# A change to a kernel

A Trainium2 kernel in raw Bass. Each change is traced through the code before it is run; then its result is given, and at the end why.

## The inputs

From the reference program:

~~~python
D_MODEL = 1024
BATCH = 1
SEQ = 1024
DEPTH = 1
GRID_W = 64
CTX_LEN = 256
D_RNN = D_MODEL
LRU_BLOCKS = 8
LRU_BLOCK_W = D_RNN // LRU_BLOCKS
LRU_CONV_W = 4
LRU_CONV_LEFT = 2
LRU_C = 8.0
NA_HEADS = 16
HEAD_DIM = 64
D_ATT = NA_HEADS * HEAD_DIM
NA_ROWS = 8
NA_COLS = 16
ROPE_BASE = 10000.0
D_FF = ((8 * D_MODEL // 3 + 127) // 128) * 128
FFN_CONV_W = 3
FFN_CONV_LEFT = 1
N_MOD = 6
EPS = 1e-6
NEG_INF = -1e30
IN_SPLITS = (D_RNN, D_RNN + D_ATT, D_RNN + 2 * D_ATT, 2 * D_RNN + 2 * D_ATT, 2 * D_RNN + 3 * D_ATT, 2 * D_RNN + 3 * D_ATT + D_MODEL)
IN_COLS = 2 * D_RNN + 3 * D_ATT + 2 * D_MODEL
CTX_KV_COLS = D_RNN + 2 * D_ATT
kernel_name = 'hybrid_rglru_natten_dit_block'
_drawn_inputs = setup_inputs
def setup_inputs(seed: int = 0) -> dict:
    key = jax.random.key(seed)
    ks = jax.random.split(key, 32)
    L = DEPTH
    def nrm(k, shape, scale):
        return jax.random.normal(k, shape, jnp.float32) * scale
    a0 = jax.random.uniform(ks[15], (L, 2, D_RNN), jnp.float32, 0.9, 0.999)
    return {
        'x': nrm(ks[0], (BATCH, SEQ, D_MODEL), 1.0),
        'c': nrm(ks[1], (BATCH, D_MODEL), 1.0),
        'ctx': nrm(ks[2], (BATCH, CTX_LEN, D_MODEL), 1.0),
        'c_ctx': nrm(ks[3], (D_MODEL,), 1.0),
        'w_mod': nrm(ks[4], (L, D_MODEL, N_MOD * D_MODEL), 0.5 * D_MODEL ** -0.5),
        'b_mod': nrm(ks[5], (L, N_MOD * D_MODEL), 0.02),
        'norm_mix_g': 1.0 + nrm(ks[6], (L, D_MODEL), 0.02),
        'norm_ffn_g': 1.0 + nrm(ks[7], (L, D_MODEL), 0.02),
        'w_in': nrm(ks[8], (L, D_MODEL, IN_COLS), D_MODEL ** -0.5),
        'lru_conv_w': nrm(ks[9], (L, LRU_CONV_W, D_RNN), LRU_CONV_W ** -0.5),
        'lru_conv_b': nrm(ks[10], (L, D_RNN), 0.02),
        'lru_wa': nrm(ks[11], (L, 2, LRU_BLOCKS, LRU_BLOCK_W, LRU_BLOCK_W), LRU_BLOCK_W ** -0.5),
        'lru_ba': nrm(ks[12], (L, 2, D_RNN), 0.02),
        'lru_wx': nrm(ks[13], (L, 2, LRU_BLOCKS, LRU_BLOCK_W, LRU_BLOCK_W), LRU_BLOCK_W ** -0.5),
        'lru_bx': nrm(ks[14], (L, 2, D_RNN), 0.02),
        'lru_lambda': jnp.log(a0) - jnp.log1p(-a0),
        'q_norm_g': 1.0 + nrm(ks[16], (L, HEAD_DIM), 0.02),
        'k_norm_g': 1.0 + nrm(ks[17], (L, HEAD_DIM), 0.02),
        'na_rpb': nrm(ks[18], (L, NA_HEADS, 2 * NA_ROWS - 1, 2 * NA_COLS - 1), 0.1),
        'w_rnn_out': nrm(ks[19], (L, D_RNN, D_MODEL), D_RNN ** -0.5),
        'w_na_out': nrm(ks[20], (L, D_ATT, D_MODEL), D_ATT ** -0.5),
        'w_out': nrm(ks[21], (L, D_MODEL, D_MODEL), D_MODEL ** -0.5),
        'w_up': nrm(ks[22], (L, D_MODEL, 2 * D_FF), D_MODEL ** -0.5),
        'ffn_conv_w': nrm(ks[23], (L, FFN_CONV_W, 2 * D_FF), FFN_CONV_W ** -0.5),
        'ffn_conv_b': nrm(ks[24], (L, 2 * D_FF), 0.02),
        'w_down': nrm(ks[25], (L, D_FF, D_MODEL), D_FF ** -0.5),
    }
def setup_inputs(seed=0):
    import zlib
    import numpy as np
    out = dict(_drawn_inputs(seed))
    spreads = {}
    factors = {'ctx': 4.167,
     'norm_mix_g': 8.0,
     'norm_ffn_g': 8.0,
     'lru_conv_b': 5.432,
     'lru_ba': 8.0,
     'lru_bx': 8.0,
     'q_norm_g': 8.0,
     'k_norm_g': 8.0,
     'na_rpb': 39.143,
     'ffn_conv_b': 8.0}
    for name, (base, spread) in spreads.items():
        noise = np.random.default_rng([zlib.crc32(name.encode()), seed]).standard_normal(out[name].shape)
        drawn = base * np.exp(spread * noise) if base else spread * noise
        out[name] = __import__('jax').numpy.asarray(drawn.astype(out[name].dtype))
    for name, factor in factors.items():
        out[name] = (out[name] * factor).astype(out[name].dtype)
    return out
~~~

## The kernel

This version passes the check below. Parts that the changes do not touch are left out, as marked.

~~~python
from contextlib import ExitStack
import numpy as np
import concourse.bass as bass
from concourse import mybir
F32 = mybir.dt.float32
F32R = mybir.dt.float32r
ALU = mybir.AluOpType
ACT = mybir.ActivationFunctionType
AX_X = mybir.AxisListType.X
P = 128
D = 1024
KC = D // P
T = 1024
C = 256
N = C + T
# ... lines 16 to 19 left out
NCT = C // P
# ... lines 21 to 26 left out
HALF = 512
# ... lines 28 to 32 left out
    last = None
# ... lines 34 to 36 left out
        last = pe.matmul(out, w_lo(k), x_hi(k), start=False, stop=(k == chunks - 1))
    return last
def build(nc, xT, ctxT, svec, c_rows, w_modk, w_shiftT, w_modT, b_mod, gains, w_fm, w_qkv, lru_w, lru_p, qk_g, rpb,
          w_mix, w_ff, w_down, ffn_p, consts, outT, yr_d, yn_d, smr_d, smn_d, x1_d, h_d, bias_d):
    with ExitStack() as top:
        def sem(name):
            return top.enter_context(nc.semaphore(name))
        def sbuf(stack, name, shape, dt=F32):
            return stack.enter_context(nc.sbuf_tensor(name, shape, dt))
# ... lines 46 to 62 left out
        ab = ExitStack()
        xnh = sbuf(ab, "xnh", [P, KC, N], F32R)
        xnl = sbuf(ab, "xnl", [P, KC, N], F32R)
        with ExitStack() as queries:
# ... lines 67 to 73 left out
        with ExitStack() as cd:
            yh = sbuf(cd, "yh", [P, KC, T], F32R)
            yl = sbuf(cd, "yl", [P, KC, T], F32R)
            with ExitStack() as rest:
                sbuf(rest, "rest_of_tokens", [P, 2 * KC * C])
# ... lines 79 to 81 left out
            with ExitStack() as stream:
# ... lines 83 to 118 left out
SEGS = ((0, C), (C, C + HALF), (C + HALF, N))
# ... lines 120 to 124 left out
def setup_block(nc, sem, sbuf, xT, ctxT, svec, c_rows, w_modk, w_shiftT, gains, b_mod, lru_p, consts, w_fm, w_qkv,
# ... lines 126 to 128 left out
    with ExitStack() as st:
# ... lines 130 to 177 left out
        with nc.Block() as block:
            @block.sync
            def _(sp):
# ... lines 181 to 185 left out
                for k in range(KC):
                    sp.dma_start(xs[:, k, 0:C], ctxT[k]).then_inc(x_in[k], 16)
                    sp.dma_start(xs[:, k, C:N], xT[k]).then_inc(x_in[k], 16)
# ... lines 189 to 226 left out
            def _(pe):
# ... lines 228 to 255 left out
                for k in range(KC):
                    pe.wait_ge(lo_done, k + 1)
                    for unit, n in ((0, 0), (0, 1), (0, 2), (1, 1), (1, 2)):
                        c0, c1 = SEGS[n]
                        out = acc[:, n, 0:c1 - c0] if unit == 0 else (ga, gf)[n - 1][:, :]
                        pe.matmul(out, wh[:, unit, k, :], xnh[:, k, c0:c1], start=(k == 0), stop=False)
                        pe.matmul(out, wh[:, unit, k, :], xnl[:, k, c0:c1], start=False, stop=False)
                        pe.matmul(out, wl[:, unit, k, :], xnh[:, k, c0:c1], start=False, stop=(k == KC - 1))
            @block.scalar
            def _(act):
# ... lines 266 to 279 left out
                for s in range(2):
                    act.wait_ge(raw_in[s], 16)
                    act.copy(flat(wh, s), raw[:, s, :]).then_inc(w_hi, 1)
                act.wait_ge(wm_used, KC)
                act.copy(mrow[0:2, :, :], acc[0:2, 0:3, :]).then_inc(mod_copied, 1)
                for k in range(KC):
                    act.wait_ge(scaled, k + 1)
                    if k < SCALED_EARLY:
                        act.copy(xnh[:, k, :], xs[:, k, :]).then_inc(hi_done, 1)
                    else:
                        act.activation(xnh[:, k, 0:C], xs[:, k, 0:C], ACT.Identity, bias=mod[:, k, 1:2])
                        act.activation(xnh[:, k, C:N], xs[:, k, C:N], ACT.Identity, bias=mod[:, k, 0:1])\
                           .then_inc(hi_done, 1)
                for j in range(3):
                    act.wait_ge(raw_in[j], 16 if j == 2 else 32)
                    act.copy(q_part(qh, j), raw[:, j, :]).then_inc(w_hi, 1)
            @block.vector
            def _(dve):
# ... lines 298 to 312 left out
                def split_low(s):
                    dve.wait_ge(raw_in[s], 16)
                    dve.wait_ge(w_hi, s + 1)
                    dve.tensor_tensor(flat(wl, s), raw[:, s, :], flat(wh, s).bitcast(F32), ALU.subtract).then_inc(w_lo, 1)
# ... lines 317 to 350 left out
                split_low(0)
                normalize(1)
                split_low(1)
# ... lines 354 to 367 left out
                SIDES = ((slice(0, C), 1), (slice(C, N), 0))
                for k in range(KC + 1):
# ... lines 370 to 378 left out
                    if k >= 1:
                        j = k - 1
                        dve.wait_ge(hi_done, k)
                        if j < SCALED_EARLY:
                            dve.tensor_tensor(xnl[:, j, :], xs[:, j, :], xnh[:, j, :].bitcast(F32), ALU.subtract)\
                               .then_inc(lo_done, 1)
                        else:
                            for cols, w in SIDES:
                                last = dve.scalar_tensor_tensor(xnl[:, j, cols], xs[:, j, cols], mod[:, j, w:w + 1],
                                                                xnh[:, j, cols].bitcast(F32), ALU.add, ALU.subtract)
                            last.then_inc(lo_done, 1)
                for j in range(3):
                    dve.wait_ge(raw_in[j], 16 if j == 2 else 32)
                    dve.wait_ge(w_hi, j + 3)
                    dve.tensor_tensor(q_part(ql, j), raw[:, j, :], q_part(qh, j).bitcast(F32), ALU.subtract)\
                       .then_inc(w_lo, 1)
XR, Q0, Q1, Q2, G, MR, MN = range(7)
# ... lines 396 to 400 left out
ATT = 2 * NT
GROUPS_ATT = ATT // 2
# ... lines 403 to 406 left out
def mixer_programs(nc, sem, sbuf, w_fm, w_qkv, lru_w, qk_g, rpb, bias_d, consts, w_mix,
                   eps, lrup, decay, xnh, xnl, qh, ql, weights, banks, yh, yl, yr_d, yn_d, smr_d, smn_d, mix_first):
    with ExitStack() as st:
        raw, fh, fl, raw_in, w_hi, w_lo = weights
        mix_in, mix_hi, mix_lo, mix_full = mix_first
        with ExitStack() as rnn:
            sbuf(rnn, "query_weights", [P, 2 * KC * 384])
            xc = sbuf(rnn, "xc", [P, N])
# ... lines 415 to 421 left out
        att = st.enter_context(ExitStack())
# ... lines 423 to 426 left out
        with ExitStack() as rot:
# ... lines 428 to 430 left out
        kcS = sbuf(att, "kcS", [P, 2, C], F32R)
        kcX = sbuf(att, "kcX", [P, 2, C], F32R)
# ... lines 433 to 435 left out
        krotB = sbuf(att, "krotB", [P, HALF])
        qrotB = sbuf(att, "qrotB", [P, HALF])
        sbuf(att, "above_rotations", [P, 256])
        krot, qrot = (krotA, krotB), (qrotA, qrotB)
        with ExitStack() as staged:
            qkv = sbuf(staged, "qkv", [P, Q_TILES, 384])
            gel = sbuf(staged, "gel", [P, T])
            with ExitStack() as gate_weights:
                lw = sbuf(gate_weights, "lw", [P, 4, P])
# ... lines 445 to 450 stand in the diff
        gqk = sbuf(st, "gqk", [P, 2, HD])
        ssq = sbuf(st, "ssq", [P, Q_TILES, 4])
        rstd = sbuf(st, "rstd", [P, 3, Q_TILES, 4])
        lp = sbuf(st, "lp", [P, 15])
        stat = sbuf(st, "stat", [P, ATT, 4])
        one = sbuf(st, "one", [P, 1])
        half_one = sbuf(st, "half_one", [P, 1])
        power = sbuf(st, "power", [P, 1])
# ... lines 459 to 470 stand in the diff
        q_banks = (T_ps[:, 0:HALF], T_ps[:, HALF:1024], O_ps[:, :])
        f_full = sem("b_f_full")
        f_free = sem("b_f_free")
        q_full = sem("b_q_full")
        q_free = sem("b_q_free")
# ... lines 476 to 481 stand in the diff
        gates_free = sem("b_gates_free")
        dve_step = sem("b_dve_step")
        mean_square = sem("b_mean_square")
        rms_root = sem("b_rms_root")
        yr_ready = sem("b_yr_ready")
        yr_out = sem("b_yr_out")
        shifted = sem("b_shifted")
        sig_done = sem("b_sig_done")
        stage_out = sem("b_stage_out")
# ... lines 491 to 507 left out
        bound_done = sem("b_bound_done")
        exp_done = sem("b_exp_done")
        inverted = sem("b_inverted")
        pt_full = sem("b_pt_full")
        pt_hi = sem("b_pt_hi")
        pt_lo = sem("b_pt_lo")
        pv_done = sem("b_pv_done")
        bottom = sem("b_bottom")
        y_done = sem("b_y_done")
# ... lines 517 to 523 stand in the diff
        def raw_count(u, i):
            if RAW[u] == 0:
                return (i * 3 + 1 + {Q0: 1, XR: 2, G: 3}[u]) * 16
            if RAW[u] == 1:
                return (i * 2 + 1 + {Q1: 1, MR: 2}[u]) * 16
            return (i * 2 + {Q2: 1, MN: 2}[u]) * 16
        def f_count(i, j):
            return i * F_USES + 3 + j + 1
        def full_count(i, j):
# ... lines 533 to 538 left out
        def f_bank(j):
            return A_ps if j % 2 == 0 and j <= F_XR + 2 else F_ps
        def hi_parts(u):
            if u in (Q0, Q1, Q2):
                j = u - Q0
# ... lines 544 to 546 left out
            return (fh[:, s, :, :].rearrange("p k c -> p (k c)"), fl[:, s, :, :].rearrange("p k c -> p (k c)"))
        values = qkv[:, :, 2 * P:3 * P].rearrange("p t (h f) -> p t h f", f=HD)
        HEAD_ROWS = (slice(0, HD), slice(HD, P))
        TR_JOBS = ((kcS, kcX, 0, C, S[:, 0, 0:C]),
# ... lines 551 to 583 left out
        def sync(sp):
            following = w_fm[1:PAIRS]
            FM = {XR: (following, 0), G: (following, 1), MR: (w_fm, 2), MN: (w_fm, 3)}
            def load(u, i):
                if u in (Q0, Q1, Q2):
                    rows, n = w_qkv[1:PAIRS], u - Q0
# ... lines 590 to 596 left out
            def store_stage(dst, i, half, n):
                sp.wait_ge(sig_done, i * 4 + n + 1)
                sp.dma_start(dst[bass.ds(i, 1), :, HALF * half:HALF * half + HALF].rearrange("a p t -> (a p) t"),
                             stage[:, :]).then_inc(stage_out, 16)
            def store_y(i, tp):
                sp.wait_ge(y_done, i * GROUPS_ATT + 2 * tp + 2)
                sp.dma_start(yn_d[bass.ds(i, 1), :, 256 * tp:256 * tp + 256].rearrange("a p t -> (a p) t"),
                             yT[:, tp % 2, :]).then_inc(yn_out[tp % 2], 16)
            def load_bias(i):
                for r in range(2):
                    sp.dma_start(bias[GW * r:GW * r + GW, :, 0:BIAS_ROWS, :].rearrange("p h e c -> p h (e c)"),
                                 bias_d[:, bass.ds(i * 2, 2), 2 - r:2 - r + BIAS_ROWS, :]
                                 .rearrange("p h e c -> p h (e c)")).then_inc(bias_in, 16)
            def load_y(k):
                sp.dma_start(raw[:, k % 2, :], yr_d[k]).then_inc(y_in[k % 2], 16)
            def turn(i, first, last):
# ... lines 613 to 621 stand in the diff
                sp.wait_ge(w_lo, split_count(Q1, i, last))
                load(MR, i).then_inc(raw_in[1], 16)
                sp.wait_ge(w_lo, split_count(Q2, i, last))
                load(MN, i).then_inc(raw_in[2], 16)
                if not first:
                    store_y(i - 1, 3)
                if first:
                    sp.wait_ge(bias_set, 16)
                    load_bias(i)
                if not last:
                    sp.wait_ge(w_lo, split_count(XR, i))
                    load(G, i).then_inc(raw_in[0], 16)
# ... lines 634 to 636 left out
                if not last:
                    sp.wait_ge(w_lo, split_count(MR, i))
                    load(Q1, i).then_inc(raw_in[1], 16)
                    store_stage(smr_d, i, 0, 0)
                    store_stage(smr_d, i, 1, 1)
                    sp.wait_ge(w_lo, split_count(MN, i))
                    load(Q2, i).then_inc(raw_in[2], 16)
                    sp.wait_ge(w_lo, split_count(G, i))
                    load(Q0, i).then_inc(raw_in[0], 16)
# ... lines 646 to 650 left out
                else:
# ... lines 652 to 655 left out
                    sp.wait_ge(w_lo, split_count(MN, i, True))
# ... lines 657 to 674 left out
        def gpsimd(pool):
# ... lines 676 to 679 left out
            for c0, n in ((0, 2), (2 + C, 3), (261 + T, 3)):
                pool.memset(pad[:, c0:c0 + n], 0.0).then_inc(set_done, 1)
# ... lines 682 to 685 left out
            def exchange_low(i, job, sigmoids):
                src, dst, c0, n, _ = TR_JOBS[job]
                cols = slice(c0, c0 + n)
# ... lines 689 to 707 left out
                pool.tensor_tensor(stage[:, :], stage[:, :], half_one[:, :].broadcast_to([P, HALF]), ALU.mult)\
                    .then_inc(sig_done, 1)
            def inverse_root(i, c):
                s0, s1 = CHUNKS[c]
                v = rstd[:, 0, s0:s1, :]
                pool.wait_ge(mean_square, i * 2 + c + 1)
                pool.tensor_tensor(rstd[:, 1, s0:s1, :], v, power[:, :].unsqueeze(1).broadcast_to(v.shape), ALU.pow)\
                    .then_inc(rms_root, 1)
            def turn(i, first, last):
# ... lines 717 to 723 stand in the diff
                pool.tensor_tensor(bias[:, :, ROW_TILE + 1:ROW_TILE + 8, :], bias[:, :, 3:10, :],
                                   colmask.unsqueeze(1).unsqueeze(1).broadcast_to([P, 2, 7, GW]), ALU.add)\
                    .then_inc(bias_done, 1)
                pool.wait_ge(bias_done, i * 3 + 2)
                pool.tensor_tensor(bias[:, :, 0:BIAS_ROWS, :], bias[:, :, 0:BIAS_ROWS, :],
                                   colmask.unsqueeze(1).unsqueeze(1).broadcast_to([P, 2, BIAS_ROWS, GW]), ALU.add)\
                    .then_inc(bias_done, 1)
                pool.wait_ge(bias_done, i * 3 + 3)
# ... lines 732 to 754 left out
        def tensor(pe):
            def chunk(bank, u, k, c0, c1):
                out = bank[:, 0:c1 - c0]
                s = SLOT[u]
                pe.matmul(out, fh[:, s, k, :], xnh[:, k, c0:c1], start=(k == 0), stop=False)
                pe.matmul(out, fh[:, s, k, :], xnl[:, k, c0:c1], start=False, stop=False)
                return pe.matmul(out, fl[:, s, k, :], xnh[:, k, c0:c1], start=False, stop=(k == KC - 1))
            def fm(i, j, u, seg, back, bank=None):
                if back:
                    pe.wait_ge(f_free, f_count(i, j) - back)
                for k in range(KC):
                    last = chunk(f_bank(j) if bank is None else bank, u, k, *SEGS[seg])
                last.then_inc(f_full, 1)
            def q_tile(i, s, first):
                c0 = P * s
                if s == 2 and not first:
                    pe.wait_ge(y_done, i * GROUPS_ATT)
                w0 = P if s < NCT else 0
                if s >= 3:
                    pe.wait_ge(q_free, i * Q_TILES + s - 2)
                last = three_passes(pe, q_banks[s % 3][:, w0:384], lambda k: xnh[:, k, c0:c0 + P],
                                    lambda k: xnl[:, k, c0:c0 + P], lambda k: qh[:, k, w0:384],
# ... lines 777 to 791 stand in the diff
                for n in jobs:
                    dst, _, c0, cols, bank = TR_JOBS[n]
                    if dst is qpS:
                        pe.wait_ge(roped, i * 4 + 2 * c + 2)
                    if n == 4:
                        pe.wait_ge(q_free, i * Q_TILES + Q_TILES)
                    if n == 3:
                        pe.wait_ge(q_free, i * Q_TILES + 9)
                    if n == 6:
# ... lines 801 to 807 left out
            def scores(i, u):
# ... lines 809 to 827 left out
                for part, k in enumerate((kcS, kcX)):
                    last = pe.matmul(b[:, P:P + C], qpS[:, h, P * t:P * t + P], k[:, h, :],
# ... lines 830 to 848 left out
            def weighted_values(i, g):
# ... lines 850 to 855 left out
                else:
                    pe.wait_ge(y_done, i * GROUPS_ATT + g)
# ... lines 858 to 879 left out
                last.then_inc(pv_done, 1)
            def mix_piece(k):
# ... lines 882 to 885 left out
                pe.matmul(F_ps, fh[:, 0, k, :], yh[:, k, 0:HALF], start=(k == 0), stop=False)
                pe.matmul(F_ps, fh[:, 0, k, :], yl[:, k, 0:HALF], start=False, stop=False)
                done = pe.matmul(F_ps, fl[:, 0, k, :], yh[:, k, 0:HALF], start=False, stop=(k == KC - 1))
                if k == KC - 1:
                    done.then_inc(mix_full, 1)
            def turn(i, first, last):
                if not first:
                    pe.wait_ge(bound_done, i * ATT)
                    pe.wait_ge(w_lo, i * UNITS + 2)
                    fm(i, F_G, G, 1, 5)
                    weighted_values(i - 1, GROUPS_ATT - 1)
                    if not last:
                        fm(i, F_G + 1, G, 2, 2)
                pe.wait_ge(w_lo, split_count(Q2, i, last))
                gates = GATES_FIRST if first else GATES_LAST if last else GATES_AFTER
                for s in range(Q_TILES):
                    if last and s == 6:
                        fm(i, gelu_use(i, 1), G, 2, 2)
# ... lines 904 to 908 left out
                if not last:
                    pe.wait_ge(w_lo, split_count(XR, i))
                    fm(i, F_XR, XR, 0, 2)
                else:
                    pe.wait_ge(w_lo, split_count(MR, i, True))
                    fm(i, LAST_MR, MR, 1, 2)
                transposes(i, JOBS_A)
                if not last:
                    fm(i, F_XR + 1, XR, 1, 2)
                    fm(i, F_XR + 2, XR, 2, 2)
                else:
                    fm(i, LAST_MR + 1, MR, 2, 2)
                scores(i, 0)
                if not last:
                    pe.wait_ge(w_lo, split_count(MR, i))
                    fm(i, F_MR, MR, 1, 2)
# ... lines 925 to 927 left out
                    fm(i, F_MR + 1, MR, 2, 1)
                else:
                    pe.wait_ge(f_free, f_count(i, LAST_MR))
                    scores(i, 1)
                    pe.wait_ge(w_lo, split_count(MN, i, True))
                    fm(i, LAST_MN, MN, 1, 1, F_ps)
                    transposes(i, JOBS_B)
                    fm(i, LAST_MN + 1, MN, 2, 1, F_ps)
                fill = [0]
                def piece():
                    j, k = divmod(fill[0], KC)
                    fill[0] += 1
                    if fill[0] == 1:
                        pe.wait_ge(w_lo, split_count(MN, i))
                    if k == 0:
                        pe.wait_ge(f_free, f_count(i, F_MN + j) - 1)
                    done = chunk(F_ps, MN, k, *SEGS[1 + j])
                    if k == KC - 1:
                        done.then_inc(f_full, 1)
# ... lines 947 to 963 left out
            weighted_values(PAIRS - 1, GROUPS_ATT - 1)
            mix_piece(KC - 1)
        def scalar(act):
            def split_hi(u, count):
                act.wait_ge(raw_in[RAW[u]], count)
                act.copy(hi_parts(u)[0], raw[:, RAW[u], :]).then_inc(w_hi, 1)
            def f_evac(i, j, out, func, bank=None, **kw):
                if j >= F_GATES or not (isinstance(i, int) and i == 0):
                    act.wait_ge(f_full, full_count(i, j))
                src = f_bank(j) if bank is None else bank
                return act.activation(out, src[:, 0:out.shape[1]], func, **kw).then_inc(f_free, 1)
            def q_evac(i, s, first=False):
                w0 = P if s < NCT else 0
                act.wait_ge(q_full, i * Q_TILES + s + 1)
                act.copy(qkv[:, s, w0:384], q_banks[s % 3][:, w0:384])
                if s >= 2:
                    act.wait_ge(sq_used, i * Q_TILES + s - 1)
                elif not first:
                    act.wait_ge(yn_out[s], i * 32)
                act.activation(sqs[:, s % 2, w0:256], q_banks[s % 3][:, w0:256], ACT.Square).then_inc(q_free, 1)
            def gate_pieces(i, d, pieces):
                for n in pieces:
# ... lines 986 to 991 stand in the diff
                act.wait_ge(f_free, f_count(i, gate_use(i, d, 5)))
                act.activation(gA[:, :], gR[:, :], ACT.Exp, scale=lp[:, 11 + d:12 + d])\
                   .then_inc(decayed, 1)
                act.activation(gR[:, :], gR[:, :], ACT.Tanh, scale=lp[:, 13 + d:14 + d])
                act.wait_ge(decayed, i * 4 + 2 * d + 1)
                act.activation(gD[:, :], gA[:, :], ACT.Square).then_inc(decayed, 1)
            def root(i, d):
                act.wait_ge(one_minus, i * 2 + d + 1)
                act.activation(gD[:, :], gD[:, :], ACT.Sqrt).then_inc(rooted, 1)
            def tr_high(i, jobs):
                for n in jobs:
                    dst, other, c0, cols, bank = TR_JOBS[n]
                    act.wait_ge(tr_full, i * JOBS + n + 1)
                    for h, rows in enumerate(HEAD_ROWS):
                        last = act.copy(dst[rows, h, c0:c0 + cols], bank[rows, 0:cols])
                    last.then_inc(tr_hi, 1)
                    if other is not None:
                        act.wait_ge(tr_hi, i * JOBS + n + 1)
                        for h, rows in enumerate(HEAD_ROWS):
                            last = act.copy(other[HEAD_ROWS[1 - h], h, c0:c0 + cols],
                                            dst[rows, h, c0:c0 + cols].bitcast(F32))
# ... lines 1013 to 1015 left out
            def v_high(i):
                act.wait_ge(yr_ready, i + 1)
                act.copy(vS[:, :, :, 0:HD], values).then_inc(v_hi, 1)
# ... lines 1019 to 1023 left out
            def probT_high(i, u):
                if u == 0:
                    act.wait_ge(v_lo, i + 1)
                if u >= RING:
                    act.wait_ge(pv_done, i * GROUPS_ATT + (u - RING) // 2 + 1)
                for bank in range(2):
                    act.wait_ge(pt_full, i * (2 * ATT) + 2 * u + bank + 1)
                    act.copy(probT_blocks(pth, u, bank), probT_bank(u, bank)).then_inc(pt_hi, 1)
            def bottoms(i, g):
                rows, others = HEAD_ROWS[g % 2], HEAD_ROWS[1 - g % 2]
                act.wait_ge(pv_done, i * GROUPS_ATT + g + 1)
                act.wait_ge(y_done, i * GROUPS_ATT + (g - 1 if g else 0))
                act.copy(bot[rows, :], O_ps[others, 0:256]).then_inc(bottom, 1)
            def y_high(k):
                act.wait_ge(y_in[k % 2], (k // 2 + 1) * 16)
                act.copy(yh[:, k, :], raw[:, k % 2, :]).then_inc(y_hi, 1)
            def mix_high(n):
                act.wait_ge(mix_in, 16 * n + 16)
                act.wait_ge(f_full, full_count(PAIRS - 1, LAST_MN + 1))
                act.copy(fh[:, n, :, :].rearrange("p k c -> p (k c)"), raw[:, 2, :]).then_inc(mix_hi, 1)
            def branch(i, j, n, first, bank=None):
                if not (first and n == 0):
                    act.wait_ge(stage_out, i * 64 + n * 16)
# ... lines 1047 to 1051 left out
            for seg in range(3):
                c0, c1 = SEGS[seg]
                o = 2 if seg == 0 else 5
                act.activation(pad[:, o + c0:o + c1], S[:, seg // 2, HALF * (seg % 2):HALF * (seg % 2) + c1 - c0],
                               ACT.Copy).then_inc(f_free, 1)
            def gelu(i, half):
                f_evac(i, gelu_use(i, half), gel[:, HALF * half:HALF * half + HALF], ACT.Gelu_apprx_tanh)
            def turn(i, first, last):
                if not first:
# ... lines 1061 to 1071 stand in the diff
                    for s in range(2, 5):
                        q_evac(i, s, first)
                        gate_pieces(i, *GATES_FIRST[s])
                    decays(i, 0)
                    q_evac(i, 5)
                    root(i, 0)
                    gate_pieces(i, *GATES_FIRST[5])
                elif last:
                    q_evac(i, 0)
# ... lines 1081 to 1089 left out
                    gelu(i, 1)
                else:
                    for s in range(3):
                        q_evac(i, s, first)
                        gate_pieces(i, *GATES_AFTER[s])
                    decays(i, 0)
                    q_evac(i, 3)
                    q_evac(i, 4)
                    root(i, 0)
# ... lines 1099 to 1112 stand in the diff
                    q_evac(i, 7)
                q_evac(i, 8)
                root(i, 1)
                q_evac(i, 9)
                def conv_in(seg):
                    c0, c1 = SEGS[seg]
                    o = 2 if seg == 0 else 5
                    f_evac(i, F_XR + seg, pad[:, o + c0:o + c1], ACT.Copy)
                if not last:
                    conv_in(0)
                else:
                    load_tanh(i)
                    split_hi(MN, raw_count(MN, i))
# ... lines 1126 to 1141 left out
                else:
                    split_hi(MN, raw_count(MN, i))
                    branch(i, F_MR + 1, 1, first)
                for u in range(ATT):
# ... lines 1146 to 1150 left out
                    if not last:
                        if u == 3:
                            split_hi(G, raw_count(G, i))
# ... lines 1154 to 1165 left out
            bottoms(PAIRS - 1, GROUPS_ATT - 1)
        def vector(dve):
            def split_low(u, i, last=False):
                dve.wait_ge(raw_in[RAW[u]], raw_count(u, i))
                dve.wait_ge(w_hi, split_count(u, i, last))
                hi, lo = hi_parts(u)
                dve.tensor_tensor(lo, raw[:, RAW[u], :], hi.bitcast(F32), ALU.subtract).then_inc(w_lo, 1)
# ... lines 1173 to 1183 left out
            def conv(i, first):
# ... lines 1185 to 1190 left out
                dve.wait_ge(f_free, i * F_USES + 3 if first else f_count(i - 1, F_XR + 2))
                if not first:
                    dve.wait_ge(qk_done, i * ATT)
                for o, p0, n in ((0, 0, C), (C, 259, T)):
                    then(dve.tensor_scalar(xc[:, o:o + n], pad[:, p0:p0 + n], lp[:, 0:1],
                                           lp[:, 4:5], ALU.mult, ALU.add))
                    for k in range(1, 4):
                        last = dve.scalar_tensor_tensor(xc[:, o:o + n], pad[:, p0 + k:p0 + k + n],
                                                        lp[:, k:k + 1], xc[:, o:o + n],
# ... lines 1200 to 1206 stand in the diff
                dve.tensor_reduce(ssq[:, s, g0:4], sqs[:, s % 2, HD * g0:256].rearrange("p (g f) -> p g f", f=HD),
                                  AX_X, ALU.add).then_inc(sq_used, 1)
            def gated_input(i, d):
                dve.wait_ge(f_free, f_count(i, gate_use(i, d, 5)))
                then(dve.tensor_tensor(gI[d][:, :], gI[d][:, :], xc[:, :], ALU.mult))
            def complement(i, d):
                dve.wait_ge(decayed, i * 4 + 2 * d + 2)
                dve.scalar_tensor_tensor(gD[:, :], gD[:, :], 1.0, gR[:, :], ALU.add, ALU.mult)\
                   .then_inc(one_minus, 1)
            def scan(i, d, part=0):
# ... lines 1217 to 1225 left out
                else:
                    then(dve.tensor_tensor_scan(g[:, C - 1::-1], gA[:, C - 1::-1], g[:, C - 1::-1], 0.0,
                                                ALU.mult, ALU.add))
                    then(dve.tensor_tensor_scan(g[:, N - 1:C - 1:-1], gA[:, N - 1:C - 1:-1],
                                                g[:, N - 1:C - 1:-1], g[:, 0:1], ALU.mult, ALU.add))
                    dve.wait_ge(gates_free, i + 1)
                    then(dve.tensor_tensor(h0[:, C:N], h0[:, C:N], g[:, C:N], ALU.add))
            def rnn_out(i):
                dve.wait_ge(f_free, f_count(i, gelu_use(i, 1)))
                dve.tensor_tensor(gel[:, :], gel[:, :], h0[:, C:N], ALU.mult).then_inc(yr_ready, 1)
# ... lines 1236 to 1278 left out
            def tr_low(i, jobs):
                for n in jobs:
                    dst, _, c0, cols, bank = TR_JOBS[n]
                    dve.wait_ge(tr_hi, i * JOBS + n + 1)
                    for h, rows in enumerate(HEAD_ROWS):
                        last = dve.tensor_tensor(dst[HEAD_ROWS[1 - h], h, c0:c0 + cols], bank[rows, 0:cols],
                                                 dst[rows, h, c0:c0 + cols].bitcast(F32), ALU.subtract)
                    last.then_inc(tr_lo, 1)
            def v_low(i):
                dve.wait_ge(v_hi, i + 1)
                dve.tensor_tensor(vS[:, :, :, HD:P], values, vS[:, :, :, 0:HD].bitcast(F32), ALU.subtract)\
                   .then_inc(v_lo, 1)
            def y_low(k):
                dve.wait_ge(y_in[k % 2], (k // 2 + 1) * 16)
                dve.wait_ge(y_hi, k + 1)
                dve.tensor_tensor(yl[:, k, :], raw[:, k % 2, :], yh[:, k, :].bitcast(F32), ALU.subtract)\
                   .then_inc(y_lo, 1)
            def mix_low(n):
# ... lines 1297 to 1299 left out
                dve.tensor_tensor(flat(fl), raw[:, 2, :], flat(fh).bitcast(F32), ALU.subtract).then_inc(mix_lo, 1)
# ... lines 1301 to 1315 left out
            def probT_low(i, u):
                for bank in range(2):
                    dve.wait_ge(pt_hi, i * (2 * ATT) + 2 * u + bank + 1)
                    dve.tensor_tensor(probT_blocks(ptl, u, bank), probT_bank(u, bank),
                                      probT_blocks(pth, u, bank).bitcast(F32), ALU.subtract).then_inc(pt_lo, 1)
# ... lines 1321 to 1327 left out
            def outputs(i, g, first):
                tp, rows = g // 2, HEAD_ROWS[g % 2]
                dve.wait_ge(bottom, i * GROUPS_ATT + g + 1)
                then(dve.tensor_tensor(bot[rows, :], O_ps[rows, 0:256], bot[rows, :], ALU.add))
                if g % 2 == 0 and not (first and tp < 2):
                    dve.wait_ge(yn_out[tp % 2], i * 32 + tp // 2 * 16)
                dve.tensor_tensor(yT[rows, tp % 2, :], bot[rows, :], O_ps[rows, 256:512], ALU.mult)\
                   .then_inc(y_done, 1)
            def turn(i, first, last):
                base[0] = i * total[0]
                steps[0] = 0
# ... lines 1339 to 1354 stand in the diff
                    mean_squares(i, 0)
                else:
                    head_squares(i, 4)
                scan(i, 0)
# ... lines 1359 to 1366 stand in the diff
                head_norm(1, *CHUNKS[0])
                if first:
# ... lines 1369 to 1374 stand in the diff
                head_norm(0, NCT, CHUNKS[0][1])
                complement(i, 1)
                rotate(0, 0, qrot[0])
                head_squares(i, 8)
                scan(i, 1, 0)
                head_squares(i, 9)
                mean_squares(i, 1)
                scan(i, 1, 1)
                tr_low(i, JOBS_A)
                rnn_out(i)
                if last:
                    split_low(MN, i, True)
# ... lines 1387 to 1396 left out
                if not last:
                    split_low(MN, i)
                for u in range(ATT):
# ... lines 1400 to 1410 left out
                    elif u == 4:
                        split_low(G, i)
                if last:
                    outputs(i, GROUPS_ATT - 1, False)
# ... lines 1415 to 1421 left out
        return sync, gpsimd, tensor, scalar, vector, (yr_out, stage_out, yn_out, y_lo, bound_done)
# ... lines 1423 to 1428 left out
def merge_programs(nc, sem, sbuf, xT, w_mix, w_ff, c_rows, w_modT, bm, mod, sc, total, x1, x1_d, yh, yl, yn_d, smr_d,
                   smn_d, weights, every, mixer_over, mix_first, ffn_first):
    raw, wh, wl = weights[0:3]
    with ExitStack() as st:
# ... lines 1433 to 1440 left out
        yr_out, stage_out, yn_out, yr_lo, scores_read = mixer_over
# ... lines 1442 to 1459 left out
        def sync(sp):
# ... lines 1461 to 1466 left out
            sp.wait_ge(stage_out, PAIRS * 64)
# ... lines 1468 to 1484 left out
        def gpsimd(pool):
            pool.wait_ge(yr_out, PAIRS * 16)
            pool.wait_ge(stage_out, PAIRS * 64)
# ... lines 1488 to 1548 left out
        def scalar(act):
            def w_split(n, b):
                act.wait_ge(raw_in[b], (n // 2) * 16)
                act.copy(flat(wh, b), raw[:, b, :]).then_inc(w_hi, 1)
            def y_split(n):
                act.wait_ge(ys_in[n % 2], (n // 2) * 16 + 16)
                act.copy(ah[1][:, n, :], ys[:, n % 2, :]).then_inc(y_hi, 1)
# ... lines 1556 to 1568 left out
            for n in range(2):
                act.wait_ge(full, 2 * units + 2 * n - 2)
                act.wait_ge(ffn_in[n], 16)
                act.copy(flat(wh, n), raw[:, n, :]).then_inc(ffn_hi, 1)
        def vector(dve):
            def w_split(n, b):
                dve.wait_ge(w_hi, n + 1)
                dve.wait_ge(raw_in[b], (n // 2) * 16)
                dve.tensor_tensor(flat(wl, b), raw[:, b, :], flat(wh, b).bitcast(F32), ALU.subtract)\
                   .then_inc(w_lo, 1)
            def y_split(n):
                dve.wait_ge(y_hi, n + 1)
                dve.wait_ge(ys_in[n % 2], (n // 2) * 16 + 16)
                dve.tensor_tensor(al[1][:, n, :], ys[:, n % 2, :],
                                  ah[1][:, n, :].bitcast(F32), ALU.subtract).then_inc(y_lo, 1)
            def ffn_split(n):
                dve.wait_ge(ffn_in[n], 16)
                dve.wait_ge(ffn_hi, n + 1)
                dve.tensor_tensor(flat(wl, n), raw[:, n, :], flat(wh, n).bitcast(F32), ALU.subtract).then_inc(ffn_lo, 1)
            for ph in range(3):
# ... lines 1589 to 1593 left out
                def step(n, m, b, more):
# ... lines 1595 to 1621 left out
                    if ph == 1:
                        for half in range(2):
# ... lines 1624 to 1628 left out
                            dve.tensor_tensor(al[0][:, bass.ds(m, 1), cols], out,
                                              ah[0][:, bass.ds(m, 1), cols].bitcast(F32), ALU.subtract)\
# ... lines 1631 to 1660 left out
def ffn_programs(nc, sem, sbuf, w_ff, w_down, ffn_p, mod, total, gain, ones, ident, x1, ops, xh, xl, outT, x1_d, h_d,
                 weights, every, merge_over, ffn_first):
    with ExitStack() as st:
# ... lines 1664 to 1901 left out
        def scalar(act):
            def w_high(n):
                act.wait_ge(raw_in[n % 4], raw_at(n))
                act.wait_ge(used, n - 1)
                act.copy(flat(wh, n % 2), raw_of(n)).then_inc(w_hi, 1)
# ... lines 1907 to 1915 left out
            def tr_high(step):
                for n in range(4):
# ... lines 1918 to 1921 left out
                    else:
                        last = act.copy(th[:, (0, 2, 1, 3)[n], step, :], src)
                    last.then_inc(tr_hi, 1)
            def op_high(q, g):
# ... lines 1926 to 1942 left out
                act.copy(line(op_slot(q, g)[0]), op_source(q, g)).then_inc(op_hi, 1)
# ... lines 1944 to 1969 left out
            def down_high(c):
# ... lines 1971 to 1978 left out
                act.copy(line(w_hi_c), raw_of(UP_UNITS + c)).then_inc(down_hi, 1)
# ... lines 1980 to 1985 left out
                act.copy(h_slot(xh, c), sw[:, c % 2, :]).then_inc(down_hi, 1)
# ... lines 1987 to 1995 left out
            for q in range(STRIPS):
# ... lines 1997 to 2011 left out
                act.copy(tt[:, 0, :], every[:, BANK[A11], :]).then_inc(taken, 1)
# ... lines 2013 to 2026 left out
        def vector(dve):
            def w_low(n):
                dve.wait_ge(w_hi, n + 1)
                dve.wait_ge(raw_in[n % 4], raw_at(n))
                dve.tensor_tensor(flat(wl, n % 2), raw_of(n), flat(wh, n % 2).bitcast(F32), ALU.subtract).then_inc(w_lo, 1)
# ... lines 2032 to 2034 left out
            dve.tensor_tensor(shift_step[:, :], mod[:, 3 * KC + 4:4 * KC, 0], mod[:, 3 * KC:3 * KC + 4, 0], ALU.subtract)\
# ... lines 2036 to 2049 left out
            for i in range(KC + 1):
# ... lines 2051 to 2054 left out
                if i >= 1:
                    k = ORDER_NORM[i - 1]
                    dve.wait_ge(hi_done, i)
                    dve.scalar_tensor_tensor(xl[:, k, :], x1[:, k, :], mod[:, 3 * KC + k, 0:1],
                                             xh[:, k, :].bitcast(F32), ALU.add, ALU.subtract).then_inc(lo_done, 1)
# ... lines 2060 to 2069 left out
            def tr_sums(step):
# ... lines 2071 to 2074 left out
                dve.tensor_tensor(p0, p1, p0, ALU.subtract).then_inc(tr_sum, 1)
                dve.tensor_tensor(p1, q1, p1, ALU.subtract).then_inc(tr_sum, 1)
                dve.wait_ge(tr_sum, 4 * step + 1)
                dve.scalar_tensor_tensor(q1, q1, q_shift, p0, ALU.add, ALU.subtract).then_inc(tr_sum, 1)
                dve.wait_ge(tr_sum, 4 * step + 3)
                dve.scalar_tensor_tensor(q0, q0, q_shift, q1, ALU.add, ALU.subtract).then_inc(tr_sum, 1)
            def tr_lows(step):
                for n in range(4):
# ... lines 2083 to 2086 left out
                    if n == 1:
                        last = dve.scalar_tensor_tensor(tl[:, t, step, :], tr_place(step, n), shift_step[:, step:step + 1], hi,
                                                        ALU.add, ALU.subtract)
                    else:
                        last = dve.tensor_tensor(tl[:, t, step, :], tr_place(step, n), hi, ALU.subtract)
                    last.then_inc(tr_lo, 1)
            def op_sum(q, n):
# ... lines 2094 to 2099 left out
                elif n == S3:
                    last = dve.tensor_tensor(g[:, low], a[:, low], g[:, low], ALU.subtract)
                elif n == S2:
                    dve.wait_ge(sums, 4 * q + SUM_AT[S1])
                    last = dve.tensor_tensor(s2, s1, a[:, low], ALU.subtract)
                else:
                    dve.wait_ge(op_lo, 4 * q + OP_RAW + 1)
                    dve.wait_ge(sums, 4 * q + SUM_AT[S2])
                    last = dve.tensor_tensor(a[:, high], a[:, high], s2, ALU.subtract)
                last.then_inc(sums, 1)
            def op_low(q, g):
# ... lines 2111 to 2114 left out
                dve.tensor_tensor(line(lo), op_source(q, g), line(hi).bitcast(F32), ALU.subtract).then_inc(op_lo, 1)
# ... lines 2116 to 2143 left out
            def down_low(c):
# ... lines 2145 to 2147 left out
                dve.tensor_tensor(line(w_lo_c), raw_of(UP_UNITS + c), line(w_hi_c).bitcast(F32), ALU.subtract)\
# ... lines 2149 to 2151 left out
                dve.tensor_tensor(h_slot(xl, c), sw[:, c % 2, :], h_slot(xh, c).bitcast(F32), ALU.subtract)\
# ... lines 2153 to 2288 left out
~~~

## The check

Each version is built for the chip and then run in the instruction-level simulator with its race detector on. The run must end, and the outputs must be finite and agree with the reference within bounds. A version can fail by a data race, a semaphore race, a deadlock, NaN or inf, wrong values, a read of memory that it has not written, or a refusal by the build. The simulator fills memory that was never written with NaN and refuses most reads of bytes that still belong to an earlier tile. The race detector takes semaphore waits and drains, with what follows from them, as order. Queue order serves between TensorE's matmuls and transposes, except in the row-tile case below; on another engine it does not order a compute instruction's write after an earlier compute instruction's read, whatever the distance. It also counts as data races, when nothing orders them, two engines on one PSUM bank and 32-partition quadrant, reads included; two matmuls from different row tiles of one tiling mode into one bank and quadrant; and two Pool instructions in which different Q7 cores both read or both write the same 16 partitions, the cores being counted from each operand's start partition. A wait on an engine's compute instruction covers its earlier compute instructions. Most reads of SBUF or PSUM bytes last written under another tensor's name are refused, padding included.

## Change 1, to the kernel above

~~~diff
--- before.py
+++ after.py
@@ -445,6 +445,8 @@
             swp = sbuf(staged, "swp", [P, HALF])
         pth = sbuf(st, "probT_high", [P, RING * 7, P], F32R)
         ptl = sbuf(st, "probT_low", [P, RING * 7, P], F32R)
+        with ExitStack() as gate_parts:
+            xcl_context = sbuf(gate_parts, "xcl_context", [P, C], F32R)
         stage = sbuf(st, "stage", [P, HALF])
         bias = sbuf(st, "bias", [P, 2, BIAS_ALL, GW])
         cst = sbuf(st, "cst", [P, P + 3 * GW + 2 * NT * HD])
@@ -459,12 +461,18 @@
         with ExitStack() as squares:
             sqs = sbuf(squares, "sqs", [P, 2, 256])
         yT = sbuf(st, "yT", [P, 2, 256])
+        with ExitStack() as gate_parts:
+            xch = sbuf(gate_parts, "xch", [P, 1288], F32R)
         pad = sbuf(st, "pad", [P, 1288])
         ident = cst[:, 0:P]
         colmask = cst[:, P:P + GW]
         edgemask = cst[:, P + GW:P + 3 * GW].rearrange("p (a c) -> p a c", c=GW)
         cosT = cst[:, P + 3 * GW:P + 3 * GW + NT * HD].rearrange("p (t f) -> p t f", f=HD)
         sinT = cst[:, P + 3 * GW + NT * HD:].rearrange("p (t f) -> p t f", f=HD)
+        lwh, lwl = fl[:, 0, 0:4, :], fl[:, 0, 4:8, :]
+        xcl_tokens = fh[:, 0, :, :].rearrange("p k c -> p (k c)")
+        xch_of = lambda seg: xch[:, (2, 5, 5)[seg] + SEGS[seg][0]:(2, 5, 5)[seg] + SEGS[seg][1]]
+        xcl_of = lambda seg: xcl_context[:, :] if seg == 0 else xcl_tokens[:, SEGS[seg][0] - C:SEGS[seg][1] - C]
         S, lower, F_ps = banks
         T_ps, O_ps = lower[:, 0:1024], lower[:, 1024:1024 + HALF]
         A_ps = S[:, 1, HALF:1024]
@@ -476,6 +484,7 @@
         sq_used = sem("b_sq_used")
         conv_done = sem("b_conv_done")
         lw_in = sem("b_lw_in")
+        gate_hi, gate_lo = sem("b_gate_hi"), sem("b_gate_lo")
         decayed = sem("b_decayed")
         one_minus = sem("b_one_minus")
         rooted = sem("b_rooted")
@@ -517,7 +526,7 @@
         yn_out = [sem(f"b_yn_out{n}") for n in range(2)]
         SLOT = {XR: 0, G: 1, MR: 1, MN: 0}
         RAW = {Q0: 0, Q1: 1, Q2: 2, XR: 0, MR: 1, MN: 2, G: 0}
-        ORDER = {Q0: 0, Q1: 1, Q2: 2, XR: 3, MR: 4, MN: 5, G: 6}
+        ORDER = {Q0: 0, Q1: 1, Q2: 2, MR: 3, XR: 4, MN: 5, G: 6}
         LAST_ORDER = {Q0: 0, Q1: 1, Q2: 2, MR: 3, MN: 4}
         def split_count(u, i, last=False):
             return i * UNITS + 2 + (LAST_ORDER if last else ORDER)[u] + 1
@@ -613,9 +622,10 @@
                 if not first:
                     sp.wait_ge(bound_done, i * ATT)
                     load_bias(i)
-                    sp.wait_ge(pv_done, i * GROUPS_ATT)
                 sp.dma_start(lw[:, :, :].rearrange("p a b -> p (a b)"),
                              lru_w[bass.ds(i, 1)].rearrange("a p c -> (a p) c")).then_inc(lw_in, 16)
+                if not first:
+                    sp.wait_ge(pv_done, i * GROUPS_ATT)
                 sp.wait_ge(w_lo, split_count(Q0, i, last))
                 if not last:
                     load(XR, i).then_inc(raw_in[0], 16)
@@ -717,7 +727,7 @@
                 if first:
                     inverse_root(i, 0)
                 pool.wait_ge(bias_in, i * 32 + 32)
-                pool.wait_ge(conv_done, i + 1)
+                pool.wait_ge(conv_done, 2 * i + 2)
                 pool.tensor_tensor(bias[:, :, ROW_TILE:ROW_TILE + 9:8, :], bias[:, :, 2:11:8, :],
                                    edgemask.unsqueeze(1).broadcast_to([P, 2, 2, GW]), ALU.add)\
                     .then_inc(bias_done, 1)
@@ -777,15 +787,17 @@
                                     lambda k: ql[:, k, w0:384], KC)
                 last.then_inc(q_full, 1)
             def gate_pieces(i, d, pieces):
-                if d == 0 and pieces[0] == 0:
-                    pe.wait_ge(lw_in, i * 16 + 16)
-                    pe.wait_ge(conv_done, i + 1)
                 for n in pieces:
                     c0, c1 = SEGS[n % 3]
                     j = gate_use(i, d, n)
                     pe.wait_ge(f_free, f_count(i, j) - 2)
-                    pe.matmul(f_bank(j)[:, 0:c1 - c0], lw[:, 2 * (n // 3) + d, :], xc[:, c0:c1],
-                              start=True, stop=True).then_inc(f_full, 1)
+                    if d == 0 and n < 3:
+                        pe.wait_ge(gate_lo, 4 * i + n + 2)
+                    m = 2 * (n // 3) + d
+                    out = f_bank(j)[:, 0:c1 - c0]
+                    pe.matmul(out, lwh[:, m, :], xch_of(n % 3), start=True, stop=False)
+                    pe.matmul(out, lwh[:, m, :], xcl_of(n % 3), start=False, stop=False)
+                    pe.matmul(out, lwl[:, m, :], xch_of(n % 3), start=False, stop=True).then_inc(f_full, 1)
             def transposes(i, jobs):
                 c = 0 if jobs == JOBS_A else 1
                 pe.wait_ge(roped, i * 4 + 2 * c + 1)
@@ -986,6 +998,13 @@
                     c0, c1 = SEGS[n % 3]
                     f_evac(i, gate_use(i, d, n), (gR, gI[d])[n // 3][:, c0:c1], ACT.Sigmoid,
                            bias=lp[:, 5 + 2 * (n // 3) + d:6 + 2 * (n // 3) + d])
+            def gate_weights_high(i):
+                act.wait_ge(lw_in, i * 16 + 16)
+                act.copy(lwh, lw[:, :, :]).then_inc(gate_hi, 1)
+            def gate_input_high(i, seg):
+                c0, c1 = SEGS[seg]
+                act.wait_ge(conv_done, 2 * i + (1 if seg == 0 else 2))
+                act.copy(xch_of(seg), xc[:, c0:c1]).then_inc(gate_hi, 1)
             def decays(i, d):
                 if d == 1:
                     act.wait_ge(gates_free, i + 1)
@@ -1061,11 +1080,16 @@
                     act.wait_ge(qk_done, i * ATT)
                     for u in (Q0, Q1, Q2):
                         split_hi(u, raw_count(u, i))
+                gate_weights_high(i)
+                if not first:
                     bottoms(i - 1, GROUPS_ATT - 1)
                     act.wait_ge(yr_out, i * 16)
                 gelu(i, 0)
+                gate_input_high(i, 0)
                 if not last:
                     gelu(i, 1)
+                gate_input_high(i, 1)
+                gate_input_high(i, 2)
                 if first:
                     q_evac(i, 0, first)
                     q_evac(i, 1, first)
@@ -1099,14 +1123,15 @@
                     gate_pieces(i, *GATES_AFTER[4])
                     q_evac(i, 5)
                     gate_pieces(i, *GATES_AFTER[5])
-                if not last:
-                    split_hi(XR, raw_count(XR, i))
                 split_hi(MR, raw_count(MR, i))
                 q_evac(i, 6)
                 gate_pieces(i, *(GATES_FIRST if first else GATES_AFTER)[6])
                 if first:
                     q_evac(i, 7)
                     gate_pieces(i, *GATES_FIRST[7])
+                if not last:
+                    split_hi(XR, raw_count(XR, i))
+                if first:
                     decays(i, 1)
                 else:
                     decays(i, 1)
@@ -1200,7 +1225,17 @@
                                                         ALU.mult, ALU.add)
                         if k < 3:
                             then(last)
-                last.then_inc(conv_done, 1)
+                    last.then_inc(conv_done, 1)
+            def gate_weights_low(i):
+                dve.wait_ge(gate_hi, 4 * i + 1)
+                dve.tensor_tensor(lwl, lw[:, :, :], lwh.bitcast(F32), ALU.subtract).then_inc(gate_lo, 1)
+            def gate_input_low(i, seg, first):
+                c0, c1 = SEGS[seg]
+                dve.wait_ge(conv_done, 2 * i + 2)
+                dve.wait_ge(gate_hi, 4 * i + seg + 2)
+                if seg == 0 and not first:
+                    dve.wait_ge(stage_out, i * 64)
+                dve.tensor_tensor(xcl_of(seg), xc[:, c0:c1], xch_of(seg).bitcast(F32), ALU.subtract).then_inc(gate_lo, 1)
             def head_squares(i, s):
                 g0 = 2 if s < NCT else 0
                 dve.wait_ge(q_free, i * Q_TILES + s + 1)
@@ -1339,16 +1374,25 @@
                 if not first:
                     for u in (Q0, Q1, Q2):
                         split_low(u, i, last)
+                gate_weights_low(i)
                 conv(i, first)
+                gate_input_low(i, 0, first)
+                gate_input_low(i, 1, first)
                 if not first:
                     outputs(i - 1, GROUPS_ATT - 1, False)
-                for s in range(4):
+                gate_input_low(i, 2, first)
+                early = not first and not last
+                for s in range(3):
                     head_squares(i, s)
+                if early:
+                    gated_input(i, 0)
+                head_squares(i, 3)
                 if first:
                     dve.wait_ge(const_in, 32)
                     then(dve.tensor_scalar(gqk[:, 0, :], gqk[:, 0, :], HD ** -0.5, None, ALU.mult))
                     head_squares(i, 4)
-                gated_input(i, 0)
+                if not early:
+                    gated_input(i, 0)
                 complement(i, 0)
                 if first:
                     head_squares(i, 5)
@@ -1359,8 +1403,6 @@
                 if not first:
                     head_squares(i, 5)
                     mean_squares(i, 0)
-                if not last:
-                    split_low(XR, i)
                 split_low(MR, i, last)
                 head_squares(i, 6)
                 inverse_roots(i, 0)
@@ -1369,6 +1411,8 @@
                     head_squares(i, 7)
                 gated_input(i, 1)
                 rotate(1, 0, krot[0])
+                if not last:
+                    split_low(XR, i)
                 if not first:
                     head_squares(i, 7)
                 dve.wait_ge(roped, i * 4 + 1)
~~~

### Trace

1. Hunks in order.
 - `xcl_context` [P,256] is opened and closed just before `stage`, so it lies over stage's first 1 KiB. `xch` [P,1288] lies the same way under `pad`.
 - `lwh`/`lwl` are views of `fl` slot 0, and `xcl_tokens` is a view of `fh` slot 0.
 - Semaphores `gate_hi` and `gate_lo` are new. `ORDER` swaps MR (now 3) and XR (now 4).
 - sync: the `lw` load moves above `wait_ge(pv_done, i * GROUPS_ATT)`.
 - Pool: `conv_done` becomes 2i+2.
 - PE: gates become three F32R passes, and the `lw_in`/`conv_done` waits give way to `gate_lo`.
 - ACT: high parts are added, and `split_hi(XR)` moves later.
 - DVE: `conv_done` is raised per side, low parts are added, and `gated_input` and `split_low(XR)` move.

2. Does `xch` spoil pad's zeros? Pool sets columns 0..1, 258..260 and 1285..1287. `xch_of` covers 2..257, 261..772 and 773..1284. The two sets are disjoint, so conv's border reads still find bytes written as `pad`, and the data columns are rewritten by `conv_in` before the next conv.

3. Does `gate_input_high(i, 0)` overwrite pad while conv reads it?
 - It waits for 2i+1, the context side's last instruction. That side reads columns 0..258.
 - The token side starts at `p0=259`, so columns 2..257 are no longer needed. Segments 1 and 2 wait for 2i+2.
 - Each side increments once, giving two per turn, so Pool's 2i+2 agrees with the count.

4. Counts of the new semaphores. ACT raises `gate_hi` for the weights (4i+1) and the segments (4i+2, 3, 4). DVE waits for 4i+1 and 4i+seg+2. DVE raises `gate_lo` in the same order, and PE waits for 4i+n+2 on d=0, n<3. At i=0 that is 2, 3, 4; at i=1 it is 6, 7, 8. PE's later pieces follow those waits, so both the weights and the inputs are covered.

5. `xcl_context` against `stage`. `gate_input_low(0)` waits for `stage_out >= i * 64`, so the preceding turn's four stores have landed. ACT's next `branch` follows its evacuation of every gate piece through `f_full`, so PE has finished with those bytes. On the first turn there was no store to wait for.

6. `fh`/`fl` slot 0.
 - MN held it in the previous turn. ACT evacuates MN's results through `f_full` in its branches before the next turn begins; the exact lines are left out.
 - At the far end, `split_hi(XR)` now follows the last printed gate evacuation, and `decays(i, 1)` comes directly after. DVE's `split_low(XR)` waits for `w_hi`, so it inherits that order.
 - G and MR live in slot 1 and do not meet these views.

7. `ORDER` against the actual sequence. ACT now copies MR then XR, DVE subtracts MR then XR, and the counts are 3 then 4. sync waits for XR before MR. The last turn has no XR and keeps `LAST_ORDER`. The numbers match.

8. Is there a cycle at the start of a turn?
 - ACT: Q highs, `gate_weights_high` (needs `lw_in`), `bottoms(i-1,7)`, `gelu(i,0)`, `gate_input_high(0)`, `gelu(i,1)`, segments 1 and 2.
 - DVE: lows, conv, gate lows 0 and 1, then `outputs(i-1,7)`, which needs `bottom`.
 - PE: G, `weighted_values(i-1,7)` (needs the earlier `y_done` values), G again.
 - Nothing in this chain waits backwards, so no deadlock is seen here.

9. Operands. The hi and lo views are F32R in SBUF, widths are at most 512 columns, and each gate group starts with `start=True` in one bank. `lwh` is [P,4,128], matching `lw`. These are legal.

10. The moved `lw` load: which bytes does it write?
 - `lw` sits inside `staged`, after `qkv` ([P,10,384], 15360 bytes, from the ten tiles that q_evac 0..9 imply) and `gel` (4096 bytes). It therefore occupies offsets 19456 to 21504. `swp`, 2048 bytes, shares that place.
 - `staged` closes, and `pth` and `ptl` are then allocated from the same base, each RING*7*512 bytes. RING is left out. With RING = 3 the two take 10752 bytes each and end at 21504, exactly the size of the staged group.
 - `lw` then covers blocks 17..20 of `ptl`, in ring slot 2.

11. Who still reads those bytes at the load?
 - ATT is 16 and GROUPS_ATT is 8. The last group holds units 14 and 15, and unit 14 falls in ring slot 2.
 - At the start of turn i, PE runs `pe.wait_ge(bound_done, i * ATT)`, then G, then `weighted_values(i - 1, GROUPS_ATT - 1)`, which reads `ptl`.
 - sync now runs `wait_ge(bound_done, i * ATT)`, `load_bias(i)`, then the DMA into `lw`. At i=1 it passes at bound_done 16, the same value that lets PE begin, while `pv_done` may still be 7.
 - Before the change, `sp.wait_ge(pv_done, i * GROUPS_ATT)` (8 at i=1) stood between them. Now it stands after the DMA.

12. Could another wait restore the order?
 - `bound_done` marks the bounds of the scores, which precede the probabilities, their transposes and PV.
 - `store_y(i - 1, 3)`, which waits for `y_done`, comes later on sync.
 - ACT's writes into `qkv` and `gel` are held behind `bottoms`, which waits for `pv_done`; the DMA has no such guard. `bound_done` does not cover DVE's `probT_low` writes for unit 14 either.
 - The Trainium skill says a DMA does not itself wait on semaphores; any wait happens on the issuing sequencer, so nothing later can hold it.
 - With RING = 5 the bytes fall in slot 0, which holds unit 15. With RING = 4 they are slot 1, unit 13, whose group 6 `bound_done` does not cover either. A larger ring could move them clear.

13. Weighing. The new views and counts close. The load of `lw` over the tail of `ptl` has lost the wait that ordered it after the last PV group's reads, in every turn after the first. Both the DMA and the matmuls are released by the same `bound_done` value, so the race detector should report a data race. The residual doubt is the unseen RING.

Verdict before the run: it fails with a data race (chance of passing: 17 in 100).

### Result

The version failed with a data race.

~~~text
RaceCondition: Single-core race (core 0)
WRITE(lw) without proper synchronization with prior op READ(probT_low) which is PE instruction #972, but this WRITE is only synchronized with PE instructions through #944. The current op is SDMA packets on HWDGE queue of SP (qSPDynamicHW) engines 0,1,2,3,4,5,6,7,8,9,10,11,12,13,14,15 (#61 on engine 0).
Prior Instruction I-2807 :  PE Matmult out=[dt.float32@banks_set+3072:[[4096, 128], [1, 256]]] in=[dt.float32r@probT_low_set+2432:[[2688, 128], [-1792, 2], [1, 128]], dt.float32r@vS_set+128:[[2560, 128], [1, 128]]] start_tensor_calc=False stop_tensor_calc=False tile_size=(128, 128) tile_position=(0, 0) 
Current Instruction I-582 :  SP DMACopy out=[dt.float32@lw_set:[[512, 128], [1, 512]]] in=[dt.float32@lru_w_set+65536:[[512, 128], [1, 512]]] queue=qSPDynamicHW mode=Copy oob_is_err=True cce_op=AluOpType.bypass single_packet=False ant_dge_precooked=True  update:S[b_lw_in]+=16
~~~

## Trying a fix

Steps 10 to 12 found it: `WRITE(lw)` is DMA I-582, and `READ(probT_low)` is PE matmul I-2807, PE instruction #972, beyond the covered #944. The block stride 2688 gives RING = 3. The repair must restore `pv_done` ahead of the load, where sync issues it.

~~~diff
--- before.py
+++ after.py
@@ -623,8 +623,7 @@
                     sp.wait_ge(bound_done, i * ATT)
                     load_bias(i)
+                    sp.wait_ge(pv_done, i * GROUPS_ATT)
                 sp.dma_start(lw[:, :, :].rearrange("p a b -> p (a b)"),
                              lru_w[bass.ds(i, 1)].rearrange("a p c -> (a p) c")).then_inc(lw_in, 16)
-                if not first:
-                    sp.wait_ge(pv_done, i * GROUPS_ATT)
                 sp.wait_ge(w_lo, split_count(Q0, i, last))
                 if not last:
~~~

At turn i, `pv_done` reaches 8i only after `weighted_values(i - 1, GROUPS_ATT - 1)`, so every read of `ptl` precedes the load. The new risk is a cycle, since ACT now waits for `lw_in` before `bottoms`. The printed waits of that PE group rest on the previous turn's work, so none appears. No count or space changes. A hidden fault in the gate views, or in left-out lines, remains the main doubt. Chance of passing: 84 in 100.

The patched version passed the check.

The pass confirms the cure: `lw` is again ordered after the previous turn's PV reads, and no second fault showed. It gives up the earlier issue of the load in later turns; the split gate products stay. The cause's "block stride 2688" is wrong: 2688 elements is the partition step, or 21 blocks of 128, which still gives RING = 3. The patched version was not run on a chip.

## Why change 1 failed

The rule comes from the check and its message: a wait or an explicit drain, or what follows from them, must order a DMA's write after an engine's earlier reads of the same bytes. Before the change, `sp.wait_ge(pv_done, i * GROUPS_ATT)` ahead of the load did so. A run on a chip could go wrong too: the Trainium skill's architecture overview says that engines synchronise only through semaphores, so `lw` could land on blocks not yet read.

The trace in hindsight. The verdict was right. Steps 10 and 11 decided it: the byte overlap, and one `bound_done` value releasing both sides. Step 10 assumed RING = 3 because the line is left out; the message bears it out, and block 19, one of the two blocks that the matmul reads, lies in the predicted range, ring slot 2. Step 12's claims that `bound_done` would cover neither DVE's writes for unit 14 nor group 6 rest on left-out lines; the message names one PE read alone, in the last group. Step 6's account of MN's evacuation also rests on left-out lines; the patched version passed with those views in place.

To carry over. When a DMA load moves ahead of a semaphore wait, work out in bytes which earlier tensors its destination overlays, and check that the waits still ahead of it cover their last readers and writers, here the reads of the final PV group of the previous turn.
